# A change to a kernel

A Trainium2 kernel in raw Bass. Each change is traced through the code before it is run; then its result is given, and at the end why.

## The inputs

From the reference program:

~~~python
D_MODEL = 1024
BATCH = 1
SEQ = 256
DEPTH = 2
N_EVEN = (DEPTH + 1) // 2
N_ODD = DEPTH // 2
NORM_EPS = 1e-6
D_FF = 2816
CONV_WIDTH = D_MODEL // 2
CONV_GROUPS = 8
CONV_TAPS = 3
RWKV_WIDTH = D_MODEL - CONV_WIDTH
RWKV_HEAD = 64
RWKV_HEADS = RWKV_WIDTH // RWKV_HEAD
DECAY_RANK = 32
ICLR_RANK = 32
GATE_RANK = 96
RWKV_GN_EPS = 64e-5
RWKV_SHIFT_COLS = 3 * RWKV_WIDTH + DECAY_RANK + ICLR_RANK + GATE_RANK
EVEN_IN = 3 * CONV_WIDTH + RWKV_SHIFT_COLS
_RWKV_SPLITS = (RWKV_WIDTH, 2 * RWKV_WIDTH, 3 * RWKV_WIDTH,
                3 * RWKV_WIDTH + DECAY_RANK, 3 * RWKV_WIDTH + DECAY_RANK + ICLR_RANK)
MLA_HEADS = 8
Q_RANK = 384
KV_RANK = 256
NOPE_DIM = 128
ROPE_DIM = 64
V_DIM = 128
QK_DIM = NOPE_DIM + ROPE_DIM
ODD_IN = Q_RANK + KV_RANK + ROPE_DIM
ROPE_THETA = 10000.0
Q_BLOCK = 128
ATTN_SCALE = QK_DIM ** -0.5
DEPTH_2 = 1
CHUNK = 64
D_CONV = 512
CONV_WIDTH_2 = 31
N_HEADS = 8
HEAD_DIM = 64
D_ATTN = N_HEADS * HEAD_DIM
D_MIX = D_CONV + D_ATTN
EPS = 1e-6
def setup_inputs(seed=0):
    out = dict(first_inputs(seed))
    for name, value in second_inputs(seed + 1).items():
        if name != "x":
            out[name + "_2"] = value
    return out
def setup_inputs(seed=0):
    import zlib
    import numpy as np
    out = dict(_drawn_inputs(seed))
    spreads = {}
    factors = {'rwkv_w_up': 3.009,
     'rwkv_k_k': 4.663,
     'rwkv_k_a': 7.826,
     'rwkv_ln_w': 8.0,
     'rwkv_ln_b': 5.745,
     'mla_q_a_norm': 8.0,
     'mla_kv_a_norm': 8.0,
     'mla_q_norm': 8.0,
     'mla_k_norm': 8.0,
     'ffn1_norm_2': 3.399,
     'conv_b_2': 3.432,
     'conv_ln_b_2': 7.648,
     'out_norm_conv_2': 12.328,
     'ffn2_norm_2': 4.72,
     'mix_norm_2': 3.93,
     'conv_ln_g_2': 4.027,
     'out_norm_attn_2': 8.0}
    for name, (base, spread) in spreads.items():
        noise = np.random.default_rng([zlib.crc32(name.encode()), seed]).standard_normal(out[name].shape)
        drawn = base * np.exp(spread * noise) if base else spread * noise
        out[name] = __import__('jax').numpy.asarray(drawn.astype(out[name].dtype))
    for name, factor in factors.items():
        out[name] = (out[name] * factor).astype(out[name].dtype)
    return out
~~~

## The kernel

This version passes the check below. Parts that the changes do not touch are left out, as marked.

~~~python
from contextlib import ExitStack
import numpy as np
import concourse.bass as bass
from concourse import mybir
F32 = mybir.dt.float32
F32R = mybir.dt.float32r
I32 = mybir.dt.int32
ALU = mybir.AluOpType
ACT = mybir.ActivationFunctionType
X = mybir.AxisListType.X
P = 128
T = 256
# ... lines 13 to 21 left out
RW = 512
# ... lines 23 to 25 left out
CHUNK = 64
# ... lines 27 to 29 left out
Q_RANK, KV_RANK, NOPE, ROPE, V_DIM = 384, 256, 128, 64, 128
# ... lines 31 to 42 left out
    def done(self, instruction, name):
        self.finished += 1
        assert self.value[name] == self.finished, (name, self.value[name], self.finished)
        instruction.then_inc(self.sem, 1)
# ... lines 47 to 66 left out
    same = s // CHUNK == t // CHUNK
# ... lines 68 to 81 left out
    for row in (0, 32):
# ... lines 83 to 99 left out
    def put(name, value, row=0):
# ... lines 101 to 130 left out
def weight_units(a):
    units = []
    def add(gu, dn=()):
# ... lines 134 to 181 left out
    half, col = RW // 2, lambda i, n=RW: w[:, i:i + n]
# ... lines 183 to 200 left out
def build(nc, units_gu, units_dn, x_in, positions, constants, params, low_rank, final_gain, out, stages=STAGES):
# ... lines 202 to 206 left out
    with ExitStack() as ctx:
# ... lines 208 to 226 left out
        SLOT = 1032
        arena = sb("arena", [P, 21, SLOT])
# ... lines 229 to 234 left out
        banks = ctx.enter_context(nc.psum_tensor("banks", [P, 8, 512], F32))
        def const(name, n=P):
            return cst[0:n, CONST_COLS[name]]
# ... lines 238 to 240 left out
        def c4(s):
            return arena[:, s, 0:4 * T].rearrange("p (j t) -> p j t", j=4)
        def flat(s, n=4 * T, m=P):
            return arena[0:m, s, 0:n]
        ident = const("ident")
# ... lines 246 to 253 left out
        gu_used, dn_used = sem("gu_used"), sem("dn_used")
        gate_ready, gate_summed, lo_copied, halves_added = (sem(n) for n in ("gate_ready", "gate_summed", "lo_copied",
# ... lines 256 to 273 left out
        lo_half = arena[:, 16, 0:4 * T].rearrange("p (u i t) -> p u i t", u=2, i=2)
# ... lines 275 to 279 left out
        def hi_gu(act, pair, p):
            landed(act, gu_landed, pair, p)
            count(act, gu_used, 2 * pair + p - 1)
            nc.scalar.copy(gu_hi[:, p, :], raw_gu[:, p, :]).then_inc(gu_hi_ready, 1)
# ... lines 284 to 287 left out
        def hi_dn(act, pair, p, n=DN):
            landed(act, dn_landed, pair, p)
            count(act, dn_used, 2 * pair + p - 1)
            nc.scalar.copy(dn_hi[:, p, 0:n], raw_dn[:, p, 0:n]).then_inc(dn_hi_ready, 1)
# ... lines 292 to 295 left out
        def lo_dn(dve, pair, p, n=DN):
# ... lines 297 to 300 left out
        def lo_dn_pool(pool, pair, p, n=DN):
# ... lines 302 to 305 left out
        def three_products(out, left, right, first, last, begun=None):
# ... lines 307 to 356 left out
        def gained_pe(pe, s):
            order = [(t, b) for t in range(2) for b in range(4)] if s == 0 else [(t, b) for b in range(4) for t in range(2)]
            for t, b in order:
                if s == 0:
                    pe.wait_ge(x_loaded[t], 16)
                elif b % 2 == 0:
                    pe.wait_ge(x_ready, 4 * s - 4 + 2 * t + b // 2 + 1)
                for i in range(2):
                    ins = nc.tensor.transpose(banks[:, first_bank(s) + b, i * T + t * P:i * T + (t + 1) * P],
                                              x[:, t, (2 * b + i) * P:(2 * b + i + 1) * P], ident)
                if t == 1:
                    ins.then_inc(xT_ready, 1)
        def rstd_row_dve(dve, s):
            dve.wait_ge(rstd_ready, rstds_before(s) + 2)
            nc.vector.tensor_scalar(rstd_half[:, :], rstd[:, :], 0.5, None, ALU.mult).then_inc(half_ready, 1)
            for t in range(2):
                ins = nc.vector.tensor_scalar(rstd_diag[:, t, :], ident, rstd[:, t:t + 1], None, ALU.mult)
            ins.then_inc(diag_ready, 1)
        def rstd_row_pe(pe, s):
# ... lines 376 to 378 left out
            for t in range(2):
                ins = nc.tensor.matmul(banks[:, 7, t * P:(t + 1) * P], const("ones"), rstd_diag[:, t, :], start=True, stop=True)
            ins.then_inc(row_summed, 1)
        def rstd_row_act(act, s):
            act.wait_ge(row_summed, ffn_index(s) + 1)
            nc.scalar.copy(rstd_row, banks[:, 7, 0:T]).then_inc(row_ready, 1)
        def ffn_index(s):
            return sum(k == "ffn" for k in stages[:s])
        def add_to_x(dve, s):
# ... lines 388 to 391 left out
            elif stages[s] == "fox":
# ... lines 393 to 395 left out
            for t in range(2):
                for c in range(2):
                    if 2 * t + c < 3:
                        dve.wait_ge(quarters_summed, 3 * s + 2 * t + c + 1)
                    else:
                        dve.wait_ge(gu_used if stages[s] == "even" else dn_used, last_unit[s])
                    nc.vector.scalar_tensor_tensor(
                        out=x[:, t, c * 512:(c + 1) * 512], in0=banks[:, (0 if stages[s] == "mla" else 4) + 2 * t + c, :],
                        scalar=1.0 if scale is None else scale[:, t:t + 1],
# ... lines 405 to 408 left out
        def ffn_act(act, pair, p, f, ahead, both=None, load=True):
            if load:
                load_dn(act, pair + p, 1 - p)
            hi_dn(act, pair, p)
# ... lines 413 to 423 stand in the diff
            if ahead and both is None:
                hi_gu(act, pair + 1, p)
        FIRST_UP_BANKS = (5, 3)
        SECOND_BANK = 2
        def seam_bank(s):
            return 4 - first_bank(s)
        def ffn_dve(dve, pair, p, f, ahead, both=None, bank=None, up_bank=None):
            if both is None:
                bank = 2 * p if bank is None else bank
                up_bank = bank if up_bank is None else up_bank
                dve.wait_ge(gu_used, 2 * pair + p + 1)
                nc.vector.tensor_tensor(silu[:, p, :], banks[:, bank, 0:T], rstd_row, ALU.mult).then_inc(gate_ready, 1)
# ... lines 436 to 438 left out
            else:
                dve.wait_ge(lo_copied, 2 * both + 1)
                nc.vector.tensor_tensor(silu[:, p, :], banks[:, 2 * p, 0:T], lo_half[:, p, 0, :],
# ... lines 442 to 444 left out
                dve.wait_ge(lo_copied, 2 * both + 2)
                nc.vector.tensor_tensor(act32[:, p, :], banks[:, 2 * p + 1, 0:T], lo_half[:, p, 1, :],
# ... lines 447 to 454 left out
            if ahead and both is None:
                lo_gu(dve, pair + 1, p)
        def ffn_first_up(pe, s):
            pair, bank = first_pair[s], seam_bank(s)
            if s > 0:
                pe.wait_ge(gu_lo_ready, 2 * pair + 1)
            gate, up = banks[:, bank, 0:T], banks[:, FIRST_UP_BANKS[0] if s == 0 else bank, T:2 * T]
# ... lines 462 to 470 left out
            if s == 0:
# ... lines 472 to 486 left out
                ins.then_inc(gu_used, 1)
# ... lines 488 to 494 left out
            ins.then_inc(gu_used, 1)
        def high_first(s):
            return s == 0 or stages[s - 1] == "even"
        def second_up_high_first(pe, s):
            pair = first_pair[s]
            for side in range(2):
                if s == 0:
                    pe.wait_ge((second_gate, gu_hi_ready)[side], side + 1)
                else:
                    pe.wait_ge(gu_hi_ready, 2 * pair + 2)
                for k in range(KD):
                    w = slice((side * KD + k) * P, (side * KD + k + 1) * P)
                    sums = banks[:, (SECOND_BANK, FIRST_UP_BANKS[1])[side], side * T:(side + 1) * T]
# ... lines 508 to 510 left out
            for side in range(2):
                for k in range(KD):
                    w = slice((side * KD + k) * P, (side * KD + k + 1) * P)
                    sums = banks[:, (SECOND_BANK, FIRST_UP_BANKS[1])[side], side * T:(side + 1) * T]
                    ins = nc.tensor.matmul(sums, gu_lo[:, 1, w], h_hi[:, k, :], start=False, stop=k == KD - 1)
            ins.then_inc(gu_used, 1)
        def ffn_up(pe, pair, p, f, both=True):
# ... lines 518 to 522 left out
            for side in range(2):
                for k in range(KD):
                    w = slice((side * KD + k) * P, (side * KD + k + 1) * P)
                    ins = three_products(banks[:, 2 * p, side * T:(side + 1) * T],
                                         (gu_hi[:, p, w], gu_lo[:, p, w]), (h_hi[:, k, :], h_lo[:, k, :]),
                                         k == 0, k == KD - 1)
            ins.then_inc(gu_used, 1)
        def high_weights(p, side, first=True):
            for k in range(KD):
                w = slice((side * KD + k) * P, (side * KD + k + 1) * P)
                ins = nc.tensor.matmul(banks[:, 2 * p + side, :], gu_hi[:, p, w],
                                       h_both[:, k, :, :].rearrange("p i t -> p (i t)"), start=first and k == 0,
                                       stop=not first and k == KD - 1, skip_group_check=not first)
            return ins
        def low_weights(p, side, first=False):
            for k in range(KD):
                w = slice((side * KD + k) * P, (side * KD + k + 1) * P)
                ins = nc.tensor.matmul(banks[:, 2 * p + side, 0:T], gu_lo[:, p, w], h_hi[:, k, :], start=first and k == 0,
                                       stop=not first and k == KD - 1, skip_group_check=first)
            return ins
        def ffn_up_joined(pe, pair, p, f):
# ... lines 544 to 552 stand in the diff
            pe.wait_ge(act_lo_ready, f + 1)
            for t in range(2):
                tok = slice(t * P, (t + 1) * P)
                for c in range(2):
                    w = slice(c * 512, (c + 1) * 512)
                    ins = three_products(banks[:, 4 + 2 * t + c, :], (act_hi[:, p, tok], act_lo[:, p, tok]),
                                         (dn_hi[:, p, w], dn_lo[:, p, w]), first, last)
                    if last and 2 * t + c < 3:
# ... lines 561 to 612 left out
        def ffn_all_act(act, s):
            b, f = first_pair[s], ffn_number(s)
            if s == 0:
                h_hi_act(act, s)
                landed(act, gu_landed, 0, 0)
                nc.scalar.copy(gu_hi[:, 0, UP_HALF], raw_gu[:, 0, UP_HALF]).then_inc(gu_hi_ready, 1)
# ... lines 619 to 622 left out
                nc.scalar.copy(gu_hi[:, 1, GATE_HALF], raw_gu[:, 1, GATE_HALF]).then_inc(second_gate, 1)
                act.wait_ge(second_gate, 1)
                nc.scalar.copy(gu_hi[:, 1, UP_HALF], raw_gu[:, 1, UP_HALF]).then_inc(gu_hi_ready, 1)
# ... lines 626 to 737 left out
        def part_used(eng, s, u, part):
            eng.wait_ge((gu_used, dn_used)[part], 2 * first_pair[s] + u + 1)
        (KC, SWT, E0, EM, E1, AI, GATE, KKN, INV, AT_, BT_, KT_, RT_, KH, RC, VC, BV, CB, CC, CU, YC) = range(21)
        AB, MT, MI, XB = KC, SWT, E0, EM
# ... lines 742 to 748 left out
        D_AT = ((7, 0), (2, 0), (7, 256))
        Y_AT = {1: 6, 2: 2, 3: 3}
        def even_names():
            halves = lambda *name: [(*name, 0), (*name, 1)]
            pe = [("tile", 0), ("tile", 3), "key_norm", ("tile", 6), "decay_in", "iclr_in", "cumsum", "gate_in", "ab"]
            pe += [("tile", 9)] + halves("m", -1)
            for l in range(NL):
                pe += halves("x", l) + [("tok", TOKS[l]) if l < 3 else ("ak", "rk")[l - 3]] + halves("inc", l)
                pe += halves("m", l) * (l < NL - 1) + ["a_crossed"] * (l == 0) + [("tile", 11 + l)] * (l in (1, 4))
            pe += ["rb", ("tok", "v"), "g", "bonus", "uw", ("tile", 18), "phi", "d", "q", ("phi_s", 1), "y0",
# ... lines 759 to 763 left out
            for l in range(NL):
                act += [("tok", TOKS[l])] * (l < 3) if l < 3 else []
                act += (halves("m", l) if l < NL - 1 else []) + ["a_crossed"] * (l == 0) + evac(11 + l, 12 + l)
            act += [("tok", "v")] + evac(16, 17) + ["g"] + evac(17, 18) + ["uw"] + evac(18, 19) + ["phi"] + evac(19, 21) + ["y0"]
# ... lines 768 to 771 left out
            dve += ["kh"] + mix(8, 9) + ["mt0", "mt1", "ab", "kt"] + mix(9, 11)
            for l in range(NL):
                dve += halves("x", l) + ["ak"] * (l == 3) + halves("mt", l) + (["rt", "ec"], ["bonus"], [], [], ["rk"])[l]
# ... lines 775 to 785 left out
        def tok(slot):
            return arena[:, slot, 0:1024].rearrange("p (j m c) -> p j m c", j=4, m=2)
        def prob(slot):
            return arena[:, slot, 0:1024].rearrange("p (q t) -> p q t", t=CHUNK)
        def two_slots(slot):
            return arena[:, :, :].rearrange("p a b -> p (a b)")[:, slot * SLOT:slot * SLOT + 2048].rearrange(
                "p (q c) -> p q c", c=P)
        ga, uw = two_slots(E1), two_slots(RC)
        u_conv = arena[:, CU, 0:4 * 258].rearrange("p (j t) -> p j t", j=4)
        phi = arena[:, PHI, 0:1024].rearrange("p (j n t) -> p j n t", j=4, n=2)
        state, state_sum = (arena[:, ST, at:at + 256].rearrange("p (j t) -> p j t", j=4) for at in (0, 768))
        state_bd = arena[:, ST, 256:768].rearrange("p (j t) -> p j t", j=4)
# ... lines 798 to 801 left out
        x_ss, x_bias = mla_stats[:, 16:20], mla_stats[:, 20:22]
        x_scaled = [arena[:, slot, 0:D] for slot in (RC, VC)]
        def low(a, b, i):
            return act32[a:b, i, :]
        def rows64(g):
# ... lines 807 to 812 stand in the diff
        EV = {}
        if "even" in stages:
            for eng, names in zip(("pe", "act", "dve", "pool"), even_names()):
                EV[eng] = Steps(sem(f"rwkv_{eng}_steps"), names)
        def after(eng, who, name):
# ... lines 818 to 824 left out
        def tile_target(i):
            if i in LOW_TILES:
                return low(0, 96, i - 4)
            if i < MIXED:
                return c4(KC if i < 4 else RC if i < 10 else VC)[:, (i if i < 4 else i - 6 if i < 10 else i - 10), :]
            c, j = divmod(i - MIXED, 4)
            return u_conv[:, j, 2:258] if c == 1 else c4((CC, CU, CB)[c])[:, j, :]
# ... lines 832 to 835 left out
        def even_pool(pool, s):
# ... lines 837 to 843 left out
            after(pool, "pe", ("inc", NL - 1, 1))
            done(nc.gpsimd.memset(flat(PHI), 0.0), "phi0")
            done(nc.gpsimd.memset(arena[:, ST, 256:768], 0.0), "bd0")
        def even_act(act, s):
            done = EV["act"].done
            cp = nc.scalar.copy
            two = lambda b: banks[:, b:b + 2, :]
# ... lines 851 to 857 left out
                else:
                    ins = cp(tile_target(i), tile_place(i))
                done(ins, ("evac", i))
            def copy_m(l, h):
# ... lines 862 to 869 stand in the diff
                    ins = copy_a(0, 6)
                else:
                    if name == "k":
                        after(act, "dve", "bonus")
                    ins = cp(split2(flat({"b": B_TOK, "k": K_TOK, "v": V_TOK}[name])), two(6))
                done(ins, ("tok", name))
# ... lines 876 to 903 left out
            def square_k(j):
                after(act, "dve", ("mix", j))
                return nc.scalar.activation(c4(INV)[:, j, :], c4(KC)[:, j, :], ACT.Square, scale=pcol("k_k", j))
# ... lines 907 to 925 left out
            done(nc.scalar.activation(split2(flat(SWT)), two(2), ACT.Sigmoid), "decay_sig")
# ... lines 927 to 984 left out
            done(cp(uw[:, 0:8, :].rearrange("p (b q) c -> p b (q c)", b=2), two(2)), "uw")
# ... lines 986 to 989 left out
            for n in (1, 2):
                for g in range(2):
                    ins = cp(phi[rows64(g), :, n - 1, rows64(g)],
                             banks[rows64(g), 4 + n, 0:256].rearrange("p (j t) -> p j t", j=4))
# ... lines 994 to 1007 left out
            def conv_hi(a, b):
                for j in range(a, b):
                    after(act, "dve", ("y_conv", j))
                    done(cp(h_hi[:, j, :], c4(YC)[:, j, :]), ("conv_hi", j))
# ... lines 1012 to 1015 left out
            done(nc.scalar.activation(split2(flat(RSY)), two(2), ACT.Ln, scale=1.0 / 64, bias=eps_col[:, 1:2]), "ln_y")
# ... lines 1017 to 1023 left out
            for j in range(4):
                after(act, "dve", ("gated", j))
                done(cp(h_hi[:, 4 + j, :], c4(YS)[:, j, :]), ("y_hi", j))
# ... lines 1027 to 1029 left out
        def by_chunk(slot, c):
            return c4(slot).rearrange("p j (m c t) -> p c j m t", m=2, c=2)[:, c]
        def even_dve(dve, s):
# ... lines 1033 to 1035 left out
            two = lambda b: banks[:, b:b + 2, :]
            split2 = lambda ap: ap.rearrange("p (b n) -> p b n", b=2)
            cols = lambda name, n: par[:, PARAM_COLS[name].start:PARAM_COLS[name].start + n]
            def mix(i):
                after(dve, "act", ("evac", i))
# ... lines 1041 to 1050 stand in the diff
                join = const(f"join{LEVELS[l]}").rearrange("p (q t) -> p q t", q=1).to_broadcast([P, 8, CHUNK])
                own("kt")
                for h in range(2):
                    after(dve, "pe", ("x", l, h))
                    done(tt(eights(arena[:, XB, h * 512:(h + 1) * 512]), eights(banks[:, 2 + h, :]), join, ALU.mult),
                         ("x", l, h))
                between()
                for h in range(2):
                    half = arena[:, MT, h * 512:(h + 1) * 512]
                    after(dve, "pe", ("inc", l, h))
                    own(("mt", l - 1, h) if l else "mt1")
                    done(tt(half, half, banks[:, 4 + h, :], ALU.add), ("mt", l, h))
            dve.wait_ge(x_ready, 4 * s)
            for t in range(2):
                if t == 0:
                    after(dve, "act", "rstd_x0")
                else:
                    dve.wait_ge(rstd_ready, rstds_before(s) + 2)
                for c in range(2):
                    done(ts(x_scaled[t][:, c * 512:(c + 1) * 512], quarter(t, c), rstd[:, t:t + 1], None, ALU.mult),
# ... lines 1071 to 1086 left out
            done(ts(split2(flat(INV)), two(6), 1e-24, None, ALU.max), "key_ss")
# ... lines 1088 to 1093 left out
            for j in range(4):
                ins = stt(out=c4(KKN)[:, j, :], in0=c4(KC)[:, j, :], scalar=pcol("k_k", j), in1=c4(INV)[:, j, :],
# ... lines 1096 to 1098 left out
            done(tt(flat(BT_), flat(KKN), flat(AI), ALU.mult), "b")
            after(dve, "act", "e0")
            done(stt(out=flat(AT_), in0=flat(KKN), scalar=-1.0, in1=flat(E0), op0=ALU.mult, op1=ALU.mult), "at")
            after(dve, "act", "em")
            own("b")
            done(tt(flat(BT_), flat(BT_), flat(EM), ALU.mult), "bt")
            lo_gu(dve, *unit(s, 3))
            after(dve, "act", "factor")
# ... lines 1107 to 1118 stand in the diff
            mix(10)
            level(0)
            own(("mix", 9))
            after(dve, "act", "mid")
            done(tt(flat(RT_), flat(RC), flat(E1), ALU.mult), "rt")
            done(tt(ec[:, :, 0:3], flat(E1).rearrange("p (j n c) -> p j n c", j=4, c=CHUNK)[:, :, 0:3, CHUNK - 1],
# ... lines 1125 to 1128 left out
            for j in range(4):
                ins = stt(out=c4(RC)[:, j, :], in0=c4(RC)[:, j, :], scalar=pcol("r_k", j), in1=c4(KH)[:, j, :],
# ... lines 1131 to 1136 left out
            def ak():
                after(dve, "pe", "ak")
                masked(AK, 6, "before2", "ak")
# ... lines 1140 to 1143 left out
            masked(RK, 6, "not_after2", "rk")
            after(dve, "pe", "rb")
            masked(RB, 2, "not_after2", "rb")
# ... lines 1147 to 1149 left out
            done(tt(split2(flat(BV)), two(6), split2(flat(VC)), ALU.mult), "bv")
            own("bv")
            for j in range(4):
                ins = ts(c4(BV)[:, j, :], c4(BV)[:, j, :], pcol("ln_b", j), None, ALU.add)
# ... lines 1154 to 1156 left out
            done(nc.vector.tensor_copy(uw[:, 8:16, :].rearrange("p (b q) c -> p b (q c)", b=2), two(4)), "uw")
            lo_gu(dve, *unit(s, 7))
            def decay_end(n):
                return ec[:, :, n:n + 1].to_broadcast([P, 4, CHUNK])
            def block_diagonal(n):
# ... lines 1162 to 1164 left out
                for g in range(2):
                    ins = nc.vector.tensor_copy(state_bd[rows64(g), :, rows64(g)], state[rows64(g), :, :])
# ... lines 1167 to 1220 left out
            for some in ((0, 1, 2), (3,)):
# ... lines 1222 to 1225 left out
                for j in some:
                    after(dve, "act", ("conv_hi", j))
                    done(tt(h_lo[:, j, :], c4(YC)[:, j, :], h_hi[:, j, :].bitcast(F32), ALU.subtract), ("conv_lo", j))
            lo_dn(dve, *unit(s, 9))
            after(dve, "act", "rstd_y")
            y = c4(YS)
# ... lines 1232 to 1235 left out
            for j in range(4):
                done(tt(y[:, j, :], y[:, j, :], c4(RSY)[:, j, :], ALU.mult), ("normed", j))
                own(("normed", j))
                done(stt(out=y[:, j, :], in0=y[:, j, :], scalar=pcol("ln_w", j), in1=c4(BV)[:, j, :],
                         op0=ALU.mult, op1=ALU.add), ("affine", j))
                own(("affine", j))
                done(tt(y[:, j, :], y[:, j, :], c4(GATE)[:, j, :], ALU.mult), ("gated", j))
# ... lines 1243 to 1251 left out
        def even_pe(pe, s):
            done = EV["pe"].done
            mm = nc.tensor.matmul
            for t in range(2):
                for b in range(4):
                    if b % 2 == 0:
                        after(pe, "dve", ("scaled", t, b // 2))
                    for i in range(2):
                        ins = nc.tensor.transpose(banks[:, b, i * T + t * P:i * T + (t + 1) * P],
                                                  x_scaled[t][:, (2 * b + i) * P:(2 * b + i + 1) * P], ident)
                    if t == 1:
                        ins.then_inc(xT_ready, 1)
            def tile(i, ks=range(KD)):
                u, place = divmod(i, 3)
                w = (dn_weights if place == 2 else gu_weights)(pe, s, u)
                if ks[0] == 0 and i >= 6:
                    after(pe, *(("dve", ("mix", i - 2)) if i - 2 < MIXED else ("act", ("evac", i - 2))))
                m = 96 if i in LOW_TILES else P
                for k in ks:
                    ins = three_products(tile_place(i), w((DN if place == 1 else 0) + k * m, m), (h_hi[:, k, :], h_lo[:, k, :]),
                                         k == 0, k == KD - 1)
                if ks[-1] == KD - 1:
                    if place == 0:
                        done(ins, ("tile", i))
                    else:
                        ins.then_inc((gu_used, dn_used)[place - 1], 1)
                return ins
            def low_rank(name, first, a, b, i):
                for j in range(4):
                    ins = mm(banks[:, first + j // 2, (j % 2) * T:(j % 2 + 1) * T], lora[a:b, i, j * P:(j + 1) * P],
                             low(a, b, i), start=True, stop=True)
                done(ins, name)
            def over_heads(name, slot, first):
                for b in range(2):
# ... lines 1286 to 1307 stand in the diff
                        at = (j % 2 * 2 + m) * CHUNK
                        for c in range(2):
                            ins = mm(banks[rows64(1 - c), 4 + j // 2, at:at + CHUNK], c4(AT_)[64:P, j, chunk_of(2 * m + c)],
                                     const("eye2")[64:P, :], start=True, stop=True)
                done(ins, "a_crossed")
            def turn(name, source):
                for j in range(4):
                    for m in range(2):
                        ins = nc.tensor.transpose(banks[:, 6 + j // 2, (j % 2 * 2 + m) * P:(j % 2 * 2 + m + 1) * P],
                                                  source[:, j, m * P:(m + 1) * P], ident)
                done(ins, ("tok", name))
            def by_problem(name, h, bank, left, right):
                for q in range(8):
                    for c in range(2):
# ... lines 1322 to 1339 stand in the diff
                    hi, lo = w(k * P, P)
                    if part == "hi":
                        high_products(tile_place(0), (hi, lo), h_hi[:, k, :], k == 0)
                    else:
# ... lines 1344 to 1363 left out
            done(ins, "cumsum")
            after(pe, "dve", "key_ss")
            after(pe, "act", "gate_sig")
            low_rank("gate_in", 6, 0, GATE_RANK, 1)
# ... lines 1368 to 1397 stand in the diff
                tile(11 + l, range(2, 5))
                if l < NL - 1:
                    after(pe, *(("act", ("tok", TOKS[l])) if l < 3 else ("dve", "ak")))
                    after(pe, "dve", ("mt", l, 1))
                    turn_m(l)
                    if l == 0:
                        turn_a_crossed()
                tile(11 + l, range(5, KD))
            a_tok, b_tok, k_tok, v_tok = (None, *(tok(n) for n in (B_TOK, K_TOK, V_TOK)))
            after(pe, "act", ("tok", "b"))
            scores("rb", BT_, RT_, 2)
            after(pe, "dve", "rk")
            after(pe, "dve", ("mix", 13))
            turn("v", c4(VC))
            tile(16)
            after(pe, "dve", ("mt", NL - 1, 1))
            after(pe, "act", ("tok", "v"))
            for j in range(4):
                for m in range(2):
                    for g in range(2):
                        for c in range(2):
                            ins = mm(banks[rows64(1 - c if g else c), 4 + g, (2 * j + m) * CHUNK:(2 * j + m + 1) * CHUNK],
                                     prob(AK)[rows64(c), problem(g, j, m), :], v_tok[rows64(c), j, m, rows64(g)],
# ... lines 1421 to 1427 left out
            for q in (q + 8 * g for q in range(8) for g in range(2)):
                for c in range(2):
                    ins = mm(banks[rows64(1 - c if q >= 8 else c), 2 + q // 4, q % 4 * P:(q % 4 + 1) * P],
                             prob(MT)[rows64(c), q, :], ga[rows64(c), q, :], start=True, stop=True)
# ... lines 1432 to 1435 left out
            U, W = slice(0, CHUNK), slice(CHUNK, P)
            for j in range(4):
                for n in (1, 2):
                    m, c = divmod(n, 2)
                    for g in range(2):
                        ins = mm(banks[rows64(g), 4 + n, j * CHUNK:(j + 1) * CHUNK], uw[rows64(c), problem(g, j, m), W],
                                 b_tok[rows64(c), j, m, rows64(g)], start=True, stop=True)
            done(ins, "phi")
            for n in range(3):
                m, c = divmod(n, 2)
                for j in range(4):
                    for g in range(2):
                        bank, at = D_AT[n]
                        out_ = banks[rows64(g), bank, at + j * CHUNK:at + (j + 1) * CHUNK]
                        mm(out_, b_tok[rows64(c), j, m, rows64(g)], uw[rows64(c), problem(g, j, m), U], start=True, stop=False)
                        ins = mm(out_, k_tok[rows64(c), j, m, rows64(g)], v_tok[rows64(c), j, m, rows64(g)],
                                 start=False, stop=True)
            done(ins, "d")
            for j, m, g, c in QUADS:
                ins = mm(banks[rows64(g), 3 + c, (2 * j + m) * CHUNK:(2 * j + m + 1) * CHUNK],
                         uw[rows64(c), problem(g, j, m), W], prob(RB)[rows64(c), problem(g, j, m), :], start=True, stop=True)
# ... lines 1457 to 1495 left out
            def row(k):
# ... lines 1497 to 1508 left out
                if place:
                    ins.then_inc((gu_used, dn_used)[place - 1], 1)
                elif k == KD - 1:
                    ins.then_inc(gu_used, 1)
# ... lines 1513 to 1526 left out
        at, M = 0, {}
# ... lines 1528 to 1549 left out
        at, MST, MST_AT = 0, {}, {}
# ... lines 1551 to 1596 left out
            def done(ins, name):
                MS["pool"].done(ins, name)
                pool.wait_ge(MS["pool"].sem, MS["pool"].finished)
            return done
        def mla_early_pool(pool, s, part_):
# ... lines 1602 to 1609 left out
            two = lambda ap: ap.rearrange("p (t c) -> p t c", t=2)
# ... lines 1611 to 1629 left out
        def mla_pool(pool, s):
            tt, ts, done = nc.gpsimd.tensor_tensor, nc.gpsimd.tensor_scalar, mla_pool_done(pool)
            sin, cos, minus = (M["ra"][:, i * 64:(i + 1) * 64] for i in (0, 1, 4))
            two = lambda ap: ap.rearrange("p (t c) -> p t c", t=2)
# ... lines 1634 to 1637 left out
            half = ROPE // 2
# ... lines 1639 to 1692 left out
        def mla_act(act, s):
# ... lines 1694 to 1751 left out
            def queries(g, t):
# ... lines 1753 to 1756 left out
                for i in range(2):
                    bank = 4 * g + 2 * t + i
# ... lines 1759 to 1839 left out
        def mla_dve(dve, s):
# ... lines 1841 to 1905 left out
            def shifts(g, i):
                wait(dve, MS, "pe", ("scores", g, i))
# ... lines 1908 to 1967 left out
        def mla_pe(pe, s):
# ... lines 1969 to 1991 left out
            ins.then_inc(gu_used, 1)
# ... lines 1993 to 2015 left out
            ins.then_inc(gu_used, 1)
# ... lines 2017 to 2030 left out
            up(banks[:, 5, :], ((0, 0), (1, 512)), 1, w, 512).then_inc(gu_used, 1)
# ... lines 2032 to 2043 left out
            ins.then_inc(gu_used, 1)
# ... lines 2045 to 2066 left out
            def scores(g):
                wait(pe, MS, "act", ("kT", g, 1))
                wait(pe, MS, "dve", ("qT", g, 1))
                blocks_ = ((0, slice(0, P), BLOCKS_Q[0]), (1, slice(0, T), BLOCKS_Q[1]))
                for i in range(2):
                    heads = [4 * g + 2 * i, 4 * g + 2 * i + 1]
                    for h in heads:
                        mm(banks[:, h, 0:3 * P], ident_r, mask_r, start=True, stop=False)
                        for q, keys, cols in blocks_:
                            mm(banks[:, h, cols], qT[:, h, tokens(q)], kT[:, h, keys], start=False, stop=False)
                    if i == 0:
                        wait(pe, MS, "act", ("krT", g))
                        wait(pe, MS, "dve", ("qrT", g))
                    for q, keys, cols in blocks_:
                        for h in heads:
                            r = rows64(h % 2)
                            ins = mm(banks[:, h, cols], qrT[r, h // 2, tokens(q)], krT[r, h // 2, keys],
                                     start=False, stop=q == 1)
                    done(ins, ("scores", g, i))
# ... lines 2086 to 2090 left out
            ins.then_inc(gu_used, 1)
# ... lines 2092 to 2100 left out
            wait(pe, MS, "pool", "mask")
# ... lines 2102 to 2132 left out
            out_row(0, gu_weights(pe, s, 5), 2 * n, True).then_inc(gu_used, 1)
# ... lines 2134 to 2136 left out
            out_row(3, w, D).then_inc(gu_used, 1)
# ... lines 2138 to 2143 left out
            out_row(6, w, D).then_inc(gu_used, 1)
            out_row(7, dn_weights(pe, s, 7), 0).then_inc(dn_used, 1)
        MIX["mla"] = {"pe": mla_pe, "act": mla_act, "dve": mla_dve, "pool": mla_pool, "early": mla_early_pool}
        at, Fx = 0, {}
# ... lines 2148 to 2165 left out
        at, FST = 0, {}
# ... lines 2167 to 2218 left out
        def fox_pool(pool, s):
# ... lines 2220 to 2223 left out
            nc.gpsimd.tensor_scalar(fox_mask, const("causal"), -1.0e30, None, ALU.max).then_inc(fox_mask_ready, 1)
# ... lines 2225 to 2373 left out
        def fox_dve(dve, s):
# ... lines 2375 to 2397 left out
            def shifts(g, i):
                wait(dve, FX, "pe", ("scores", g, i))
# ... lines 2400 to 2502 left out
            for t in range(2):
                for c in range(2):
                    half = x[:, t, c * 512:(c + 1) * 512]
# ... lines 2506 to 2508 left out
        def fox_pe(pe, s):
# ... lines 2510 to 2551 left out
            ins.then_inc(gu_used, 1)
# ... lines 2553 to 2556 left out
            project(6, (0, 1), w, 1024).then_inc(gu_used, 1)
            turn_u(0)
            project(6, (2, 3), dn(1), 0).then_inc(dn_used, 1)
            project(6, (4, 5, 6, 7), gu(2), 0).then_inc(gu_used, 1)
# ... lines 2561 to 2567 left out
            project(4, (2, 3), w, 1024).then_inc(gu_used, 1)
# ... lines 2569 to 2577 left out
            project(6, (0, 1), w, 1024).then_inc(gu_used, 1)
# ... lines 2579 to 2581 left out
            def scores(g):
                for i in range(2):
                    if g:
                        wait(pe, FX, "act", ("exp", 0, i))
                    pair = (2 * i, 2 * i + 1)
                    for hh in pair:
                        h = 4 * g + hh
                        mm(banks[:, hh, 0:3 * P], select_r[:, h:h + 1].to_broadcast([P, P]), c_rows[:, :],
                           start=True, stop=False)
                        mm(banks[:, hh, 0:3 * P], fox_ident, fox_mask, start=False, stop=False)
                    for q, keys, cols in ((0, slice(0, P), slice(0, P)), (1, slice(0, T), slice(P, 3 * P))):
                        for hh in pair:
                            r, j = rows64(hh % 2), 2 * g + i
                            ins = mm(banks[:, hh, cols], q_ch[r, j, tokens(q)], k_ch[r, j, keys], start=False, stop=q == 1)
                    done(ins, ("scores", g, i))
# ... lines 2597 to 2628 left out
            project(6, (4, 5, 6, 7), gu(5), 0).then_inc(gu_used, 1)
# ... lines 2630 to 2636 left out
            project(4, (4, 5), w, 1024).then_inc(gu_used, 1)
# ... lines 2638 to 2649 left out
            out_row(0, 5, w, D, False, False).then_inc(gu_used, 1)
# ... lines 2651 to 2682 left out
            out_row(4, 0, w, D, True, False).then_inc(gu_used, 1)
# ... lines 2684 to 2689 left out
            out_row(4, 2, gu(9), 0, False, False).then_inc(gu_used, 1)
# ... lines 2691 to 2757 left out
        def _(act):
            act.dma_start(cst[:, CONST_COLS["ident"]], constants[:, CONST_COLS["ident"]]).then_inc(ident_loaded, 16)
# ... lines 2760 to 2817 left out
~~~

## The check

Each version is built for the chip and then run in the instruction-level simulator with its race detector on. The run must end, and the outputs must be finite and agree with the reference within bounds. A version can fail by a data race, a semaphore race, a deadlock, NaN or inf, wrong values, a read of memory that it has not written, or a refusal by the build. The simulator fills memory that was never written with NaN and refuses most reads of bytes that still belong to an earlier tile.

## Change 1, to the kernel above

~~~diff
--- before.py
+++ after.py
@@ -413,11 +413,11 @@
             if both is not None:
                 act.wait_ge(gate_summed, both + 1)
                 nc.scalar.copy(lo_half[:, p, 0, :], banks[:, 2 * p, T:2 * T]).then_inc(lo_copied, 1)
+                act.wait_ge(gu_used, 2 * pair + p + 1)
+                nc.scalar.copy(lo_half[:, p, 1, :], banks[:, 2 * p + 1, T:2 * T]).then_inc(lo_copied, 1)
             act.wait_ge(gate_ready, f + 1)
             nc.scalar.activation(silu[:, p, :], silu[:, p, :], ACT.Silu).then_inc(silu_ready, 1)
             if both is not None:
-                act.wait_ge(gu_used, 2 * pair + p + 1)
-                nc.scalar.copy(lo_half[:, p, 1, :], banks[:, 2 * p + 1, T:2 * T]).then_inc(lo_copied, 1)
                 hi_gu(act, pair + 1, p)
             act.wait_ge(act_ready, f + 1)
             nc.scalar.copy(act_hi[:, p, :], act32[:, p, :]).then_inc(act_hi_ready, 1)
@@ -544,9 +544,9 @@
             pe.wait_ge(gu_hi_ready, 2 * pair + p + 1)
             count(pe, act_ready, f - 1)
             high_weights(p, 0)
+            high_weights(p, 1)
             pe.wait_ge(gu_lo_ready, 2 * pair + p + 1)
             low_weights(p, 0).then_inc(gate_summed, 1)
-            high_weights(p, 1)
             low_weights(p, 1).then_inc(gu_used, 1)
         def ffn_down(pe, pair, p, f, first, last):
             pe.wait_ge(dn_lo_ready, 2 * pair + p + 1)
@@ -807,6 +807,8 @@
             return slice(64 * g, 64 * g + 64)
         def problem(g, j, m):
             return 8 * g + 2 * j + m
+        def half_of(g, c):
+            return 1 - c if g else c
         def chunk_of(n):
             return slice(n * CHUNK, (n + 1) * CHUNK)
         QUADS = [(j, m, g, c) for j in range(4) for m in range(2) for g in range(2) for c in range(2)]
@@ -862,8 +864,9 @@
                 after(act, "pe", ("m", l, h))
                 done(cp(arena[:, MI, h * 512:(h + 1) * 512], banks[:, 6 + h, :]), ("m", l, h))
             def copy_a(g, first):
+                n = P if g == 0 else CHUNK
                 return cp(ga.rearrange("p (g b q) c -> p g b q c", g=2, b=2)[:, g, :, :, CHUNK:P],
-                          two(first)[:, :, 0:256].rearrange("p b (q c) -> p b q c", c=CHUNK))
+                          two(first)[:, :, 0:4 * n].rearrange("p b (q c) -> p b q c", c=n)[:, :, :, 0:CHUNK])
             def copy_tok(name):
                 after(act, "pe", ("tok", name))
                 if name == "a":
@@ -1041,10 +1044,9 @@
                 dst, m = tile_target(i), 96 if i in LOW_TILES else P
                 done(stt(out=dst[:, 1:T], in0=tile_place(i)[:, 0:T - 1], scalar=pcol("mu", mix_column(i), m), in1=dst[:, 1:T],
                          op0=ALU.mult, op1=ALU.add), ("mix", i))
-            def masked(slot, b, mask, name, apart=1):
-                pair = two(b) if apart == 1 else banks[:, b:b + 4, :].rearrange("p (i b) n -> p i b n", b=2)[:, :, 0]
+            def masked(slot, b, mask, name):
                 done(tt(arena[:, slot, 0:1024].rearrange("p (b q t) -> p b q t", b=2, t=CHUNK),
-                        pair.rearrange("p b (q t) -> p b q t", t=CHUNK),
+                        two(b).rearrange("p b (q t) -> p b q t", t=CHUNK),
                         const(mask).rearrange("p (b q t) -> p b q t", b=1, q=1).to_broadcast([P, 2, 8, CHUNK]), ALU.mult), name)
             def level(l, between=lambda: None):
                 eights = lambda ap: ap.rearrange("p (q t) -> p q t", t=CHUNK)
@@ -1107,12 +1109,12 @@
             done(tt(flat(KH), flat(KC), flat(AI), ALU.mult), "kh")
             mix(8)
             after(dve, "pe", "ab")
-            masked(MT, 2, "pairs2", "mt0", 2)
+            masked(MT, 2, "pairs2", "mt0")
             own("mt0")
             done(tt(prob(MT), prob(MT), const("eye2").rearrange("p (q t) -> p q t", q=1).to_broadcast([P, 16, CHUNK]), ALU.add),
                  "mt1")
             own("kh")
-            masked(AB, 2, "before2", "ab")
+            masked(AB, 4, "before2", "ab")
             done(tt(flat(KT_), flat(KH), flat(EM), ALU.mult), "kt")
             mix(9)
             lo_dn(dve, *unit(s, 3))
@@ -1286,22 +1288,22 @@
                     ins = mm(banks[:, first + b, :], const("head_ones"), arena[:, slot, b * 512:(b + 1) * 512],
                              start=True, stop=True)
                 done(ins, name)
-            def scores(name, left, right, b, crossed=False):
+            def scores(name, left, right, b):
                 for j, m, g, c in QUADS:
                     t, at = chunk_of(2 * m + c), (2 * j + m) * CHUNK
                     ins = mm(banks[rows64(c), b + g, at:at + CHUNK], c4(left)[rows64(g), j, t],
                              c4(right)[rows64(g), j, t], start=True, stop=True)
-                    if crossed and g == 1:
-                        ins = mm(banks[rows64(1 - c), b + 2, at:at + CHUNK], c4(left)[rows64(g), j, t],
-                                 c4(right)[rows64(g), j, t], start=True, stop=True)
                 done(ins, name)
-            def turn_a():
-                for j in range(4):
-                    for m in range(2):
-                        at = (j % 2 * 2 + m) * CHUNK
-                        ins = mm(banks[:, 6 + j // 2, at:at + CHUNK], c4(AT_)[0:64, j, m * P:(m + 1) * P],
-                                 const("eye2")[0:64, :], start=True, stop=True)
-                done(ins, ("tok", "a"))
+            def key_scores():
+                for j, m, g, c in QUADS:
+                    t, at = chunk_of(2 * m + c), (2 * j + m) * CHUNK
+                    mm(banks[rows64(half_of(g, c)), 2 + g, at:at + CHUNK], c4(BT_)[rows64(g), j, t],
+                       c4(AT_)[rows64(g), j, t], start=True, stop=True)
+                for j, c, g, m in QUADS:
+                    t, at = chunk_of(2 * m + c), (2 * j + half_of(g, c)) * CHUNK
+                    ins = mm(banks[rows64(m), 4 + g, at:at + CHUNK], c4(BT_)[rows64(g), j, t],
+                             c4(AT_)[rows64(g), j, t], start=True, stop=True)
+                done(ins, "ab")
             def turn_a_crossed():
                 for j in range(4):
                     for m in range(2):
@@ -1322,18 +1324,24 @@
                         ins = mm(banks[rows64(c), bank + h, q * CHUNK:(q + 1) * CHUNK], prob(left)[rows64(c), 8 * h + q, :],
                                  prob(right)[rows64(c), 8 * h + q, :], start=True, stop=True)
                 done(ins, name)
-            def crossing(name, bank, left, right):
-                for q in range(8):
-                    for h in range(2):
-                        for c in range(2):
-                            ins = mm(banks[rows64(1 - c if h else c), bank + h, q * CHUNK:(q + 1) * CHUNK],
-                                     prob(left)[rows64(c), 8 * h + q, :],
-                                     const("eye2")[rows64(c), :] if right is None else prob(right)[rows64(c), 8 * h + q, :],
-                                     start=True, stop=True)
-                        if q == 7:
-                            done(ins, (*name, h))
+            def joined_blocks(l):
+                last = {}
+                for j in range(4):
+                    for side in range(2):
+                        for m in range(2):
+                            for half in range(2):
+                                g = (side + m + half) % 2
+                                last[g] = mm(banks[rows64(half), 2 + g, (2 * j + m) * CHUNK:(2 * j + m + 1) * CHUNK],
+                                             prob(AB)[rows64(m), problem(g, j, half), :],
+                                             prob(MI)[rows64(m), problem(g, j, half), :], start=True, stop=True)
+                done(last[0], ("x", l, 0))
+                done(last[1], ("x", l, 1))
             def turn_m(l):
-                crossing(("m", l), 6, MT, None)
+                for g in range(2):
+                    for j in range(4):
+                        ins = nc.tensor.transpose(banks[:, 6 + g, j * P:(j + 1) * P],
+                                                  arena[:, MT, (4 * g + j) * P:(4 * g + j + 1) * P], ident)
+                    done(ins, ("m", l, g))
             w = gu_weights(pe, s, 0)
             for part, b in SEAM:
                 for k in part_of_h(pe, s, part, b):
@@ -1368,30 +1376,29 @@
             tile(8)
             after(pe, "dve", "bt")
             after(pe, "act", "mid")
-            scores("ab", BT_, AT_, 2, crossed=True)
+            key_scores()
             tile(9)
             after(pe, "dve", "mt1")
             after(pe, "act", "gate")
             turn_m(-1)
             tile(10)
             after(pe, "dve", "ab")
-            tok_source = {"b": BT_, "k": KT_}
+            tok_source = {"b": BT_, "a": AT_, "k": KT_}
             for l in range(NL):
                 after(pe, "act", ("m", l - 1, 1))
-                crossing(("x", l), 2, AB, MI)
+                joined_blocks(l)
                 if l == 2:
                     after(pe, "dve", "kt")
                 if l == 1:
                     after(pe, "act", "a_crossed")
-                    turn_a()
-                elif l < 3:
+                if l < 3:
                     turn(TOKS[l], c4(tok_source[TOKS[l]]))
-                elif l == 3:
+                tile(11 + l, range(0, 2))
+                if l == 3:
                     scores("ak", KT_, AT_, 6)
-                else:
+                elif l == 4:
                     after(pe, "dve", "rt")
                     scores("rk", KT_, RT_, 6)
-                tile(11 + l, range(0, 2))
                 for h in range(2):
                     after(pe, "dve", ("x", l, h))
                     by_problem(("inc", l, h), h, 4, XB, MT)
~~~

### Trace

1. Hunks in order.
   - `ffn_act`: the second `lo_half` copy (bank 2p+1) and its `gu_used` wait move ahead of the Silu.
   - `ffn_up_joined`: `high_weights(p, 1)` moves ahead of the `gu_lo_ready` wait.
   - `half_of` is new.
   - `copy_a` takes stride 128 for g=0, banks 6 and 7.
   - `masked` loses `apart`. MT now reads banks 2,3 (was 2,4) and AB reads 4,5 (was 2,3).
   - `key_scores` writes banks 2 to 5. `turn_a` is dropped in favour of `turn`.
   - `joined_blocks` writes banks 2,3, and `turn_m` becomes full transposes into 6,7.
   - In the level loop, `tile(11+l, 0:2)` now precedes the ak/rk scores.

2. Does ACT's earlier `gu_used` wait form a cycle? For unit f it needs PE's `low_weights(p, 1)`. PE's waits before that are `gu_hi_ready`, `act_ready` at f-1, and `gu_lo_ready`. The old code needed all three before `gate_summed`, which ACT already awaited before this Silu. None needs Silu f. DVE takes `lo_copied` at 2*both+1 and then 2*both+2, and ACT still produces them in that order. `hi_gu` still follows `gu_used`. No cycle.

3. `high_weights(p, 1)` opens bank 2p+1 with start at k=0 while the group in bank 2p is open. These are two banks, hence two zero regions. The `act_ready` wait that frees both banks stands above both calls. ACT reads bank 2p after `gate_summed`, while PE then writes only bank 2p+1. DVE reads 2p only after `lo_copied`. Sound.

4. `key_scores`, first loop: for j=0, m=0, g=0, c=0 the output is rows 0:64, bank 2, column 0. For g=1, c=0 it is rows 64:128, bank 3. The old crossed copy put the same product at rows `1 - c` of bank 4, so MT keeps its layout: physical half = half_of(g,c), column problem(g,j,m). The last trip, j=3, m=1, g=1, c=1, gives rows 0:64, bank 3, columns 448:512, inside the bank.

5. The second loop unpacks QUADS as (j,c,g,m), still all 32 combinations. Its output is rows m, bank 4+g, column (2j+half_of(g,c))*64. So AB[rows m, problem(g,j,half)] holds chunk c where half = half_of(g,c). Each bank is fed by one row tile g.

6. Is bank 5 free at "ab"? Bank 4 was already written here after the same "bt" and "mid" waits. The printed producers and readers work on bank pairs (`low_rank` writes first and first+1, readers use `two(...)`). The lines giving the banks for iclr and cumsum are left out, as is `tile_place`; nothing printed puts a live value in bank 5. Afterwards `after(pe, "dve", "ab")` orders the reads of 4,5 before `inc` writes them. The mt0 read of 2,3 is earlier on DVE, with `own("mt0")`, so the same wait covers `joined_blocks`.

7. `turn_m`: source columns (4g+j)*128 hold problems 8g+2j and 8g+2j+1, that is m=0,1, with rows = physical half. Transposed, partition is m*64+column and free is j*128+half*64+row. Hence MI[rows m, problem(g,j,half)], the layout of AB in step 5. At g=1, j=3 the source is 896:1024 and the output bank 7, 384:512. Its waits are kept: ("mt", l, 1), or mt1 and gate at l=-1, and the tok or ak copy out of 6,7. `ident` and arena slots are already transpose operands. Each g is signalled inside its loop, in the order `halves("m", ...)`.

8. `joined_blocks` contracts AB and MI over rows m and writes rows half, bank 2+g, column (2j+m)*64. That is MT's layout, so XB and MT agree in `by_problem`, and the later uw product reading `prob(MT)[rows64(c)]` is unchanged. For one j, side 0 gives g=0,1,1,0 and side 1 gives 1,0,0,1, so all eight are covered. At j=3 the final trip (1,1) is g=1 and m=1, half=0 is g=0. `last[0]` is thus the second matmul from the end (index 6 of 0..7) and `last[1]` the last. MATMULs complete in program order, so the first increment covers bank 2 and the second bank 3; the names match x0, x1.

9. Can two row tiles meet in one bank and quadrant? Within one j, trip 2 (m=1, half=0, g=1) and trip 4 (m=0, half=0, g=1) both write rows 0:64 of bank 3, at different columns, from different row tiles. Trips 3 and 5 do likewise in bank 2. The Trainium skill's PSUM page says such writes can collide on silicon and that software must keep them apart, and no wait stands between these. The old `crossing` bound each bank half to one row tile. This is a real hazard. All are PE instructions in queue order with disjoint output bytes, so an access race between engines does not arise. Whether this simulator models collision between PE row tiles is not shown. It stays open as a risk of B.

10. `turn("a", c4(AT_))`: output partition is token, columns (j%2*2+m)*128 + channel. `copy_a(0, 6)` takes 0:512, c=128, then 0:64, giving head g=0 with q=j%2*2+m and b=j//2, as before. Both shapes are [P,2,4,64]. For the g=1 copy n=64 keeps the 0:256 slice. Banks 6,7 were freed by ("m", l-1, 1), and `a_crossed` is still awaited at l=1. The second half of AT_ was already written, since `turn_a_crossed` reads it.

11. Could tile before ak deadlock? At l=3, tile(14) waits for mix or evac 12; DVE's list for the level is x, ak, mt with no mix between. Old code already needed tile(14)'s first part before inc(3), hence before mt(3). So that mix lies before ak. The same holds for tile(15) at l=4. Weight conversions for these units sit partly in left-out lines; the printed `ak` body shows none. Step names keep x, tok/ak/rk, inc, m, so `Steps.done` is satisfied. `tile(15)` records its name only in its last part.

12. Weighing: layouts, waits and step order close on printed lines. The riskiest new access is the mixed row-tile write into banks 2,3 in `joined_blocks`. For the reader it is closed by `done(last[0], ...)`, `done(last[1], ...)` and in-order completion, but not for silicon collision. Bank 5 is second. A pass is the likelier forecast; a bank conflict would be the first failure otherwise.

Verdict before the run: it passes the check (chance of passing: 70 in 100).

### Result

The version failed with a data race.

~~~text
PsumBankConflict: PSUM bank conflict (core 0): PE WRITE(banks) and the earlier PE WRITE(banks) both use PSUM bank 3, partitions 0-31, and nothing orders them: the earlier instruction is PE instruction #1409 and engine PE is only synchronized with PE instructions through #1382. PSUM collision: two Tensor Engine matmuls from different row tiles (stationary operands at SBUF partitions 64 and 0, tiling mode 64x64) write the same PSUM bank quadrant (partitions 0-63 and 0-63) without ordering. The PE array runs different row tiles of one tiling mode concurrently; on trn2 this is NRT error 1004 (PSUM_COLLISION) at 4 or more fp32 columns per matmul and silently wrong sums at 1-2 columns.
Prior Instruction I-4852 :  PE Matmult out=[dt.float32@banks_set+1600:[[4096, 64], [1, 64]]] in=[dt.float32@arena_set+1389584:[[21672, 64], [1, 64]], dt.float32@arena_set+1387520:[[21672, 64], [1, 64]]] start_tensor_calc=True stop_tensor_calc=True tile_size=(64, 64) tile_position=(64, 0) 
Current Instruction I-4854 :  PE Matmult out=[dt.float32@banks_set+1536:[[4096, 64], [1, 64]]] in=[dt.float32@arena_set+2576:[[21672, 64], [1, 64]], dt.float32@arena_set+512:[[21672, 64], [1, 64]]] start_tensor_calc=True stop_tensor_calc=True tile_size=(64, 64) tile_position=(0, 0) 
~~~

## Trying a fix

Step 9 found it. Columns 1600 and 1536 are bank 3, columns 64 and 0: its trips 2 and 4 at j=0, g=1, from row tiles 64 and 0. Each bank needs one row tile; choosing it by `m` supplies that without a wait.

~~~diff
--- before.py
+++ after.py
@@ -1055,5 +1055,6 @@
                 for h in range(2):
                     after(dve, "pe", ("x", l, h))
-                    done(tt(eights(arena[:, XB, h * 512:(h + 1) * 512]), eights(banks[:, 2 + h, :]), join, ALU.mult),
+                    crossed = arena[:, XB, 0:1024].rearrange("p (q m t) -> p m q t", m=2, t=CHUNK)[:, h]
+                    done(tt(crossed, eights(banks[:, 2 + h, :]), join, ALU.mult),
                          ("x", l, h))
                 between()
@@ -1328,9 +1329,8 @@
                 last = {}
                 for j in range(4):
-                    for side in range(2):
-                        for m in range(2):
-                            for half in range(2):
-                                g = (side + m + half) % 2
-                                last[g] = mm(banks[rows64(half), 2 + g, (2 * j + m) * CHUNK:(2 * j + m + 1) * CHUNK],
+                    for g in range(2):
+                        for half in range(2):
+                            for m in range(2):
+                                last[m] = mm(banks[rows64(half), 2 + m, (4 * g + j) * CHUNK:(4 * g + j + 1) * CHUNK],
                                              prob(AB)[rows64(m), problem(g, j, half), :],
                                              prob(MI)[rows64(m), problem(g, j, half), :], start=True, stop=True)
@@ -1400,6 +1400,6 @@
                     after(pe, "dve", "rt")
                     scores("rk", KT_, RT_, 6)
+                after(pe, "dve", ("x", l, 1))
                 for h in range(2):
-                    after(pe, "dve", ("x", l, h))
                     by_problem(("inc", l, h), h, 4, XB, MT)
                 tile(11 + l, range(2, 5))
~~~

Row tile m now writes only bank 2+m, at columns (4g+j)*64. DVE puts those eight blocks at XB problems 2(4g+j)+m, the layout `by_problem` reads. Each `inc` now needs both x steps, and DVE issues them back to back, so no cycle arises. `last[0]` and `last[1]` still end banks 2 and 3. The remaining risks are the strided view and a later fault hidden until now, such as bank 5 or the changed transposes; they weigh little. Chance of passing: 85 in 100.

The patched version passed the check.

The run confirms that the reported conflict is gone and that the new XB layout gives right values; the patched version was not run on a chip. The patch cures the fault. It gives up the start of `inc` 0 before x step 1. "Each bank needs one row tile" is too strong: `by_problem` feeds bank `bank + h` from both row tiles, in different quadrants. No other printed place needs mending.

## Why change 1 failed

The rule comes from the Trainium skill's PSUM page and from the message: different row tiles may not write one bank × quadrant at the same time, and software must order them. Disjoint columns do not help. The old `crossing` tied each 64-row half of a bank to a single c, hence to one row tile.

A chip could be harmed too: with 64 columns per matmul, the page reports error 1004 for colliding row tiles at 4 or more.

The trace in hindsight. Step 9 found the exact pair, then discounted it: "All are PE instructions in queue order with disjoint output bytes, so an access race between engines does not arise." The check fails a version for a data race, and the result reports this PSUM bank conflict as one. The guard has to be by bank × quadrant, not by address.

Step 12 rightly used in-order completion for the reader alone: it makes a semaphore increment on a last matmul sound, but does not stop overlapping execution. The Trainium skill's TensorE page shows tiles starting about 4 ns apart. "Whether this simulator models collision between PE row tiles is not shown" was no ground for 70.

Step 9's list was also short: within one j, trips 0 and 6 share bank 2 rows 0:64, and trips 1 and 7 share bank 3 rows 64:128. The layout counts in steps 7 and 8 hold. The bank 5 risk in step 12 is no fault shown; the patched version keeps that use.

To carry over. When tiled matmuls are reordered or regrouped, tabulate for each bank × quadrant the start partition of the stationary operand of every write. Writes from two different row tiles of one tiling mode, with no wait that orders them, can collide there, even at disjoint columns and in PE program order. Different quadrants of one bank may have different row tiles.
